# A change to a kernel

A Trainium2 kernel in Tile. Each change is traced through the code before it is run; then its result is given, and at the end why.

## The inputs

From the reference program:

~~~python
D_MODEL = 1024
BATCH = 1
SEQ = 128
DEPTH = 1
DEC_BATCH = 1
DEC_SEQ = 512
PAST_LEN = 128
GRID_W = 64
HEAD_DIM = 64
ATTN_DIM = D_MODEL // 2
N_HEADS = ATTN_DIM // HEAD_DIM
N_KV = 2
KV_GROUP = N_HEADS // N_KV
KV_DIM = N_KV * HEAD_DIM
CONV_DIM = D_MODEL - ATTN_DIM
CONV_WIDTH = 3
D_FF = -(-(8 * D_MODEL) // (3 * 256)) * 256
IN_DIM = ATTN_DIM + 2 * KV_DIM + 3 * CONV_DIM
ROT_PAIRS = HEAD_DIM // 4
ROPE_THETA = 10000.0
Q_BLOCK = 128
RMS_EPS = 1e-6
kernel_name = "hymba_diffusion_prefix_step"
_drawn_inputs = setup_inputs
def setup_inputs(seed: int = 0) -> dict:
    key = jax.random.key(seed)
    ks = jax.random.split(key, 20)
    f = jnp.float32
    nrm = lambda k, shape, s: jax.random.normal(k, shape, f) * s
    return {
        "x_prompt": nrm(ks[0], (BATCH, SEQ, D_MODEL), 1.0),
        "x_sample": nrm(ks[1], (DEC_BATCH, DEC_SEQ, D_MODEL), 1.0),
        "c": nrm(ks[2], (DEC_BATCH, D_MODEL), 1.0),
        "cache_k": nrm(ks[3], (DEC_BATCH, DEPTH, PAST_LEN, N_KV, HEAD_DIM), 1.0),
        "cache_v": nrm(ks[4], (DEC_BATCH, DEPTH, PAST_LEN, N_KV, HEAD_DIM), 1.0),
        "c_ctx": nrm(ks[5], (D_MODEL,), 1.0),
        "norm_mix": 1.0 + nrm(ks[6], (DEPTH, D_MODEL), 0.02),
        "norm_ffn": 1.0 + nrm(ks[7], (DEPTH, D_MODEL), 0.02),
        "w_ada": nrm(ks[8], (DEPTH, D_MODEL, 6 * D_MODEL), 0.5 * D_MODEL ** -0.5),
        "b_ada": nrm(ks[9], (DEPTH, 6 * D_MODEL), 0.02),
        "w_in": nrm(ks[10], (DEPTH, D_MODEL, IN_DIM), D_MODEL ** -0.5),
        "q_norm": 1.0 + nrm(ks[11], (DEPTH, HEAD_DIM), 0.02),
        "k_norm": 1.0 + nrm(ks[12], (DEPTH, HEAD_DIM), 0.02),
        "conv_w": nrm(ks[13], (DEPTH, CONV_WIDTH, CONV_DIM), CONV_WIDTH ** -0.5),
        "attn_out_norm": 1.0 + nrm(ks[14], (DEPTH, ATTN_DIM), 0.02),
        "conv_out_norm": 1.0 + nrm(ks[15], (DEPTH, CONV_DIM), 0.02),
        "w_out": nrm(ks[16], (DEPTH, D_MODEL, D_MODEL), D_MODEL ** -0.5),
        "w_gate_up": nrm(ks[17], (DEPTH, D_MODEL, 2 * D_FF), D_MODEL ** -0.5),
        "w_down": nrm(ks[18], (DEPTH, D_FF, D_MODEL), D_FF ** -0.5),
    }
def setup_inputs(seed=0):
    import zlib
    import numpy as np
    out = dict(_drawn_inputs(seed))
    spreads = {}
    factors = {'norm_mix': 2.856,
     'norm_ffn': 8.0,
     'q_norm': 8.0,
     'k_norm': 3.159,
     'attn_out_norm': 8.0,
     'conv_out_norm': 8.0}
    for name, (base, spread) in spreads.items():
        noise = np.random.default_rng([zlib.crc32(name.encode()), seed]).standard_normal(out[name].shape)
        drawn = base * np.exp(spread * noise) if base else spread * noise
        out[name] = __import__('jax').numpy.asarray(drawn.astype(out[name].dtype))
    for name, factor in factors.items():
        out[name] = (out[name] * factor).astype(out[name].dtype)
    return out
~~~

## The kernel

This version passes the check below. Parts that the changes do not touch are left out, as marked.

~~~python
import itertools
from contextlib import ExitStack
import concourse.bass as bass
import concourse.tile as tile
from concourse import mybir
from concourse.masks import make_identity
from concourse._compat import with_exitstack
F32 = mybir.dt.float32
F32R = mybir.dt.float32r
AF = mybir.ActivationFunctionType
ALU = mybir.AluOpType
AX = mybir.AxisListType
P = 128
D = 1024
KD = D // P
NL = 4
NT = 5
TOK = NT * P
CTX = 4
HD = 64
NH = 8
NKV = 2
GRP = NH // NKV
DFF = 2816
NF = DFF // P
HALF = TOK // 2
NKEY = 640
EPS = 1e-6
CG = 32
SOQ = [0, -300, -300, -300]
P1SEQ = 'm h a 0 1 2 3 4'
P1PRE = ('r0 r1 r2 x0 r3 x1 v0 x2 a0 w0 x3 m0 r4 h00 a1 q02 q01 x4 q00 m1 h01 h10 a2 q03 h11 p0 q04 c0')
XB = 3
XTE = [0, 1, 0, 1, 1, 1, 0, 1, 1, 0]
SEQ = ('k1 c0 q4 k4 C0 k0 K4 Q4 q0 a0 k2 F1 a1 t0 K0 k3 K1 o0 t1 F1 Q0 K2 o1 K3 F1 S0.0 F1 F1 S0.1 F1 q1 '
       'F1 F1 S1.0 F1 T0.0 S1.1 T0.1 F1 T0.2 O0.0 O0.1 S2.0 O0.2 T1.0 F1 T1.1 O1.0 S2.1 T1.2 F1 Q1 F1 '
       'S3.0 F1 r4 O1.1 F1 O1.2 F1 T2.0 F1 T2.1 S3.1 T2.2 F1 q2 F1 O2.0 F1 O2.1 S4.0 O2.2 T3.0 F1 T3.1 '
       'F1 S4.1 O3.0 F1 T3.2 O3.1 F1 S5.0 F1 O3.2 T4.0 F1 T4.1 S5.1 F1 F1 T4.2 O4.0 O4.1 F1 S6.0 O4.2 '
       'T5.0 F1 T5.1 S6.1 F1 O5.0 F1 O5.1 r0 T5.2 F1 F1 Q2 S7.0 O5.2 q3 T6.0 F1 T6.1 F1 O6.0 T6.2 S7.1 '
       'F1 F1 O6.1 S8.0 O6.2 F1 T7.0 F1 F1 S8.1 T7.1 O7.0 F1 F1 T7.2 S9.0 F1 O7.1 F1 O7.2 T8.0 F1 T8.1 '
       'F1 S9.1 O8.0 F1 F1 O8.1 T8.2 F1 T9.0 S10.0 O8.2 F1 T9.1 O9.0 F1 Q3 S10.1 T9.2 O9.1 r1 F1 S11.0 '
       'F1 T10.0 O9.2 F1 F1 S11.1 T10.1 F1 F1 F1 O10.0 S12.0 T10.2 O10.1 T11.0 F1 O10.2 T11.1 F1 S12.1 '
       'T11.2 O11.0 O11.1 F1 O11.2 F1 F1 T12.0 S13.0 F1 T12.1 O12.0 S13.1 F1 T12.2 F1 O12.1 r2 S14.0 '
       'T13.0 F1 F1 O12.2 T13.1 S14.1 F1 F1 O13.0 T13.2 S15.0 O13.1 F1 T14.0 O13.2 S15.1 F1 F1 F1 T14.1 '
       'O14.0 F1 F1 F1 T15.0 O14.1 T14.2 F1 T15.1 F1 F1 F1 O14.2 F1 O15.0 T15.2 F1 O15.1 O15.2')
GB = 6
SOP = [20, 0]
CPP = 50
GSP = 30
GSN = -100
BSE = 60
AOP = 9
NPLAIN = 2
DLA = 5
DTM = 3
DSP = 0
RLA = 8
RLB = 13
G2S = (0, 3)
QEV = '00001'
PPO = ''
RSP = 0
CRP = '0e'
PX = 2
DSI = 0
PT = 2
PRB = 4
PHB = 2
XP = 50
XPL = 400
GSE = 0
TAT = (0, 1)
AWB = 4
AO = 6
SOON = 640
SOW = -850
NA = [0, 1]
QTB = 3
WFB = 3
WHB = 4
AHEAD = 3
OSQ = 2
AFB = 4
LOADS = [0, 0, 0, 0, 2, 1, -1, 0, 3, 3, 2, 2]
O_Q, O_K, O_GB, O_GC, O_U = 0, 512, 768, 1280, 1792
def build(ctx, tc, x_prompt, x_sample, c, cache_k, cache_v, c_ctx, norm_mix, norm_ffn, w_ada, b_ada,
          w_in, q_norm, k_norm, conv_w, attn_out_norm, conv_out_norm, w_out, w_gate_up, w_down,
          rope_c, rope_s, o_prompt, o_sample, o_k, o_v):
    nc = tc.nc
    act, dve, pool, pe, sp = nc.scalar, nc.vector, nc.gpsimd, nc.tensor, nc.sync
    pools = {}
    where = {}
    def open_pool(name, side, names):
        g = tc.tile_pool(name=name, bufs=1, side=side, reuse_waits="tile")
        pools[name] = (g, g.__enter__())
        for n in names.split():
            where[n] = name
    def open_psum(name, bufs):
        g = tc.tile_pool(name=name, bufs=1, space=bass.MemoryType.PSUM, reuse_waits="tile")
        pools["psum"] = (g, g.__enter__())
        pbufs.clear()
        pbufs.update(bufs)
    def close_pool(name):
        pools[name][0].__exit__(None, None, None)
# ... lines 105 to 107 left out
    def T(tag, shape, dt=F32, bufs=1):
        seq[0] += 1
        return pools[where.get(tag, "A")][1].tile(list(shape), dt, tag=tag, bufs=bufs, name=f"{tag}_{seq[0]}")
    def PB(shape=(P, 512), dt=F32, tag="t"):
        seq[0] += 1
        if kept.get(tag):
            w = kept[tag].pop()
            n = 1
            for y in shape[1:]:
                n *= y
            w = w[:, :n] if tag != "s" else w
            if tag != "s" and len(shape) > 2:
                names = "abc"[:len(shape) - 1]
                w = w.rearrange("p (" + " ".join(names) + ") -> p " + " ".join(names), **dict(zip(names, shape[1:])))
            return w
        return pools["psum"][1].tile(list(shape), dt, tag=tag, bufs=pbufs[tag], name=f"p{tag}_{seq[0]}")
    def PS2():
        return PB((P, 2, 512), tag="s")
    def T2(shape, dt=F32):
        return T("t2", shape, dt, 2)
    def f32(ap):
        return ap.bitcast(F32)
    def early(n):
        return tc.high_priority(n)
    def split(hi, lo, src):
        act.activation(hi, src, AF.Copy)
        dve.tensor_tensor(lo, src, f32(hi), ALU.subtract)
    def mm3(out, lh, ll, rh, rl, start, stop, more=False):
        pe.matmul(out, lh, rh, start=start, stop=False, skip_group_check=more)
        pe.matmul(out, lh, rl, start=False, stop=False, skip_group_check=more)
        pe.matmul(out, ll, rh, start=False, stop=stop, skip_group_check=more)
    def rstd_of(ss, n, scale, extra=None, tag="rs"):
        w = ss.shape[1]
        ms = T("ms", (P, w), F32, 4)
        dve.tensor_scalar(ms, ss, scale, EPS, ALU.mult, ALU.add)
        r = T(tag, (P, w), F32, 6)
        pool.tensor_tensor(r, ms, neghalf[:, :w], ALU.pow)
        if extra is not None:
            dve.tensor_scalar_mul(r, r, extra)
        return r
    open_pool("A", "left", "")
    open_pool("F", "right", "of y oz ysum m0 g1 rs5 cp")
    open_pool("H", "right", " ".join(f"hH{k} hL{k}" for k in range(KD)))
    open_pool("B1", "left", "t2 tab selT identr ck cv")
    open_pool("B0", "left", "crow rows rows2 res x xT hF af")
    open_psum("pp1", {"t": 2, "c": 2, "s": 2})
    x_dram = [x_sample[0, t * P:(t + 1) * P, :] for t in range(NL)] + [x_prompt[0]]
# ... lines 155 to 158 left out
    wg = w_gate_up[0].rearrange("(k p) n -> p k n", p=P)
    wd = w_down[0].rearrange("(k p) n -> p k n", p=P)
    order, place, stream_at, phase = [], {}, [0], [0]
    def plan(key, src, ph=0, ring="w", gain=None):
        place[key] = len(order)
        order.append([key, src, ph, ring, gain, None])
    ops = [0]
# ... lines 166 to 184 left out
    sums = {}
    def load(e, later=False):
        key, src, ph, ring, gain, _ = e
        if ring == "op":
# ... lines 189 to 191 left out
        wf = T("aw", (P, a, b), F32, AWB) if ring == "a" else T("wf", (P, a, b), F32, WFB)
# ... lines 193 to 201 left out
    in_pre = [False]
    def load_split(e, wf):
        key, src, ph, ring, gain, _ = e
        a, b = src.shape[1], src.shape[2]
        wh = T(ring + "h", (P, a, b), F32R, WHB)
        wl = T(ring + "l", (P, a, b), F32R, WHB)
# ... lines 208 to 215 left out
        e[5] = (wh, wl)
    def load_next(later=False):
        load(order[stream_at[0]], later)
        stream_at[0] += 1
    def W(key):
        p = place[key]
        while not in_pre[0] and stream_at[0] < len(order):
            nxt = order[stream_at[0]][0][0]
            ahead = AO if nxt == "o" else AOP if nxt in ("g", "u", "op") else AHEAD
            if stream_at[0] > p + ahead or order[stream_at[0]][2] > phase[0]:
                break
            load_next()
        assert order[p][5] is not None, key
        return order[p][5]
    V_MIX, V_FFN, V_AON, V_CON, V_CW = 48, 56, 64, 68, 72
    ADA = [(2, 0), (2, 1), (3, 0), (3, 1), (4, 0), (4, 1)]
    CONV = [(off, ct) for ct in range(4) for off in (O_GC, O_U, O_GB)]
# ... lines 233 to 244 left out
        for kp in range(4):
            plan(("o", j, kp), wo[:, 2 * kp:2 * kp + 2, j * 512:(j + 1) * 512], 2 * j, "w", V_AON + 2 * kp)
    PLAIN, PRODS = ("A11", "A12", "A21", "A22"), ("A11", "S1", "S2", "A12", "S3", "S4", "A22")
    def plan_raw(f, x, ph=3):
        col = f * P + (DFF if x == "u" else 0)
        plan((x, f), wg[:, :, col:col + P], ph, "f")
    def plan_ops(f, names, ph=3):
        for x in names:
            plan(("op", f, x), None, ph, "op")
# ... lines 254 to 261 left out
    def ada1_load(k):
        out = []
        for h in range(2):
            wf = T("af", (P, 4, 2, P), F32, AFB)
            for i, col in enumerate((D + k * P, k * P)):
                sp.dma_start(wf[:, :, i], wa[:, 4 * h:4 * h + 4, col:col + P])
            out.append(wf)
            yield
        ada1[k] = out
        yield
# ... lines 272 to 285 left out
    def x_load():
        xt = T("x", (P, D), F32, NT)
        sp.dma_start(xt, x_dram[len(xs)])
        xs.append(xt)
    def ada1_next(n):
        for _ in range(n):
            next(loads, None)
# ... lines 293 to 312 left out
    def cond_mm(out, k, w):
        g = k % 4
        pe.matmul(out[CG * g:CG * (g + 1)], cp[:, k], w, start=(k < 4), stop=(k >= KD - 4), skip_group_check=True)
    vec = T("vec", (P, 84))
    nb = T("nb", (P, 2, KD))
    def vec_do():
        vps = PB((P, 64))
        pe.transpose(vps, rows, ident[:64, :64])
        dve.tensor_copy(vec[:, 0:64], vps)
        for i, (bo, no) in enumerate(((8, V_MIX), (32, V_FFN))):
            dve.scalar_tensor_tensor(nb[:, i], vec[:, bo:bo + KD], 1.0, vec[:, no:no + KD], ALU.add, ALU.mult)
    modA = [T(f"modA{i}", (P, KD, 2)) for i in range(2)]
    modB = [T(f"modB{i}", (P, KD, 2)) for i in range(2)]
    def mod_evict(i, f0, n, ps_sc, ps_sh):
        no = (V_MIX, V_FFN)[i]
        bo = (0, 24)[i]
        if ps_sc is not None:
            tmp = T("modt", (P, n, 2), F32, 2)
            dve.tensor_tensor(tmp, ps_sc, vec[:, no + f0:no + f0 + n].unsqueeze(2).to_broadcast([P, n, 2]), ALU.mult)
            dve.tensor_tensor(modA[i][:, f0:f0 + n, :], tmp,
                              nb[:, i, f0:f0 + n].unsqueeze(2).to_broadcast([P, n, 2]), ALU.add)
        if ps_sh is not None:
            dve.tensor_tensor(modB[i][:, f0:f0 + n, :], ps_sh,
                              vec[:, bo + f0:bo + f0 + n].unsqueeze(2).to_broadcast([P, n, 2]), ALU.add)
    hH = [T(f"hH{k}", (P, TOK), F32R) for k in range(KD)]
    hL = [T(f"hL{k}", (P, TOK), F32R) for k in range(KD)]
    def ada1_mm(k):
        while k not in ada1:
            ada1_next(1)
        rp = PB((P, 256), tag="c")
        for h, wf in enumerate(ada1[k]):
            for i in range(4):
                cond_mm(rp, 4 * h + i, wf[:, i].rearrange("p a b -> p (a b)"))
        res = T("res", (P, 256), F32, 2)
        dve.tensor_copy(res, rp)
        ada1[k] = res
    def ada1_mod(k):
        res = ada1.pop(k)
        mp = PB((P, 2, 1, 2))
        for i in range(2):
            pe.matmul(mp[:, i, 0], res[:, i * P:(i + 1) * P], sel[:, 0:2], start=True, stop=True)
        mod_evict(0, k, 1, mp[:, 0], mp[:, 1])
# ... lines 355 to 358 left out
        def turn(k):
            pe.transpose(tps[k // 4][:, k % 4 * P:(k % 4 + 1) * P], xs[t][:, k * P:(k + 1) * P], ident)
# ... lines 361 to 388 left out
    def x_norm(t):
        junk = T2((P, D), mybir.dt.bfloat16)
        ss = T("ss", (P, 1), F32, 6)
        act.activation(junk, xs[t], AF.Square, accum_out=ss)
        r = rstd_of(ss, 1, 1.0 / D)
        dve.tensor_scalar_mul(xs[t], xs[t], r)
    identr = T("identr", (P, P), F32R)
    def late_consts(_):
        dve.tensor_copy(identr, ident)
        for cc in range(2):
            dve.tensor_tensor(selT[:, cc], sel[:, cc:cc + 1].to_broadcast([P, P]),
                              ident[:, 2:3].to_broadcast([P, P]), ALU.add)
    qacc = []
    def q_mm(k, t):
        if not qacc:
            qa, qb = PS2(), PS2()
            qacc.extend([qa[:, 0], qa[:, 1], qb[:, 0], qb[:, 1], PB(tag="c")])
        wh, wl = W(("q", k // 2))
        s = slice(t * P, (t + 1) * P)
        mm3(qacc[t], hH[k][:, s], hL[k][:, s], wh[:, k % 2], wl[:, k % 2], k == 0, k == KD - 1)
    def vec2_do():
        vps = PB((P, 20))
        pe.transpose(vps, rows2, ident[:20, :20])
        dve.tensor_copy(vec[:, 64:84], vps)
    gain_rows = {nm: T("gn" + nm, (P, HD)) for nm in "qk"}
    def rows2_load():
        for nm, g in (("q", q_norm), ("k", k_norm)):
            pool.dma_start(gain_rows[nm], g[0].partition_broadcast(P))
        pool.dma_start(rows2[0:4, :], attn_out_norm[0].rearrange("(r q) -> r q", q=P))
        pool.dma_start(rows2[4:8, :], conv_out_norm[0].rearrange("(r q) -> r q", q=P))
        pool.dma_start(rows2[8:20, :], conv_w[0].rearrange("w (r q) -> (w r) q", q=P))
# ... lines 420 to 507 left out
    KA = T("KA", (P, NKV, 768), F32R)
    KB = T("KB", (P, NKV, 768), F32R)
    VS = T("VS", (P, 6, NKV, 2, HD), F32R)
    def k_split(k3):
        st = T("osq", (P, 2, NKV, 2, HD), F32R, OSQ)
        act.activation(st[:, 0], k3.unsqueeze(2).to_broadcast([P, NKV, 2, HD]), AF.Copy)
        dve.tensor_tensor(st[:, 1], k3.unsqueeze(2).to_broadcast([P, NKV, 2, HD]), f32(st[:, 0]), ALU.subtract)
        return st
    def k_turn(st, kt):
        tp = PB((P, 2, NKV, P), F32R)
        for i in range(2):
            for v in range(NKV):
                pe.transpose(tp[:, i, v], st[:, i, v].rearrange("p a d -> p (a d)"), identr)
        ks = slice(kt * P, (kt + 1) * P)
        act.activation(KA[:, :, ks], f32(tp[:, 0]), AF.Copy)
        dve.tensor_copy(KB[:, :, ks], f32(tp[:, 1]))
    def v_store(v3, kt):
        split(VS[:, kt, :, 0, :], VS[:, kt, :, 1, :], v3)
# ... lines 526 to 540 left out
    def q_split(t):
        o3 = head_norm(qraw[t], NH, t, 0)
        st = T("qT", (P, NH, 2, HD), F32R, QTB)
        act.activation(st[:, :, 0], o3, AF.Copy)
        dve.tensor_tensor(st[:, :, 1], o3, f32(st[:, :, 0]), ALU.subtract)
        return st
    def q_turn(st):
        q = T("qT", (P, NH, P), F32R, QTB)
        for g in range(2):
            tp = PB((P, 4, P), F32R)
            for h in range(4):
                pe.transpose(tp[:, h], st[:, 4 * g + h].rearrange("p a d -> p (a d)"), identr)
            act.activation(q[:, 4 * g:4 * g + 4], f32(tp), AF.Copy)
        return q
    g1 = [T("g1", (P, D), F32, 2) for _ in range(2)]
    PADW = 644
    yf = T("y", (P, 4, PADW - 2))
    ysum = T("ysum", (P, PADW - 2))
    CH = [(0, 384), (384, 256)]
    PIECES = [(0, slice(0, 384), slice(0, 384), slice(1, 385)),
              (1, slice(0, 128), slice(384, 512), slice(385, 513)),
              (1, slice(128, 256), slice(512, 640), slice(515, 643))]
    def conv_mm(off, ct, out):
        wh, wl = W(("conv", off, ct))
        for c0, n in CH:
            acc = PB((P, 512), tag="c")[:, :n]
            for k in range(KD):
                pe.matmul(acc, wh[:, k], hH[k][:, c0:c0 + n], start=(k == 0), stop=False)
                pe.matmul(acc, wh[:, k], hL[k][:, c0:c0 + n], start=False, stop=False)
                pe.matmul(acc, wl[:, k], hH[k][:, c0:c0 + n], start=False, stop=(k == KD - 1))
                if k in (2, 5):
                    yield
            out.append(acc)
            yield
# ... lines 575 to 577 left out
        for i, _ in enumerate(conv_mm(O_GC, ct, gps)):
# ... lines 579 to 586 left out
        for i, _ in enumerate(conv_mm(O_U, ct, ups)):
# ... lines 588 to 597 left out
        for i, _ in enumerate(conv_mm(O_GB, ct, bps)):
# ... lines 599 to 641 left out
    def ada_some(n):
        for _ in range(n):
            if next(ada_gen, 0) is None:
                yield
    rB = [None] * NT
    def conv_rms():
        sps = PB((P, NT), tag="c")
        for t in range(NT):
            c0 = t * P + (2 if t == CTX else 0)
            pe.matmul(sps[:, t:t + 1], ysum[:, c0:c0 + P], ones[:, 0:1], start=True, stop=True)
        r = rstd_of(sps, NT, 1.0 / 512, tag="rB")
        rB[:] = [r[:, t:t + 1] for t in range(NT)]
    filler = itertools.chain(*(conv_steps(ct) for ct in range(4)), ada_some(12))
    NFILL = 12 * 6 + 12
    used = [0]
    def F(n=1):
        for _ in range(n):
            if used[0] < NFILL:
                next(filler)
                used[0] += 1
    of = [None] * NT
# ... lines 663 to 689 left out
    GRPS = [(0, 1), (2, 3), (4,)]
    def att_t(u, g):
        kts = GRPS[g]
        n = len(kts)
        tp = PB((P, n, 2, P))
        for i, kt in enumerate(kts):
            for h in range(2):
                pe.transpose(tp[:, i, h], u[3][h][:, kt * P:(kt + 1) * P], ident)
        ph = T("ph", (P, 2, 2, P), F32R, PHB)[:, :n]
        pl = T("pl", (P, 2, 2, P), F32R, PHB)[:, :n]
        with early(SOON):
            split(ph, pl, tp)
        u[4].append((ph, pl))
# ... lines 703 to 708 left out
        last = g == len(GRPS) - 1
# ... lines 710 to 755 left out
    def ctx_t(v):
        tp = PB((P, GRP, P))
        for h in range(GRP):
            pe.transpose(tp[:, h], cu[v][:, h], ident)
        ph = T("ph", (P, GRP, P), F32R, PHB)
        pl = T("pl", (P, GRP, P), F32R, PHB)
        with early(SOON):
            split(ph, pl, tp)
        cu[v] = (ph, pl)
    def ctx_o(v):
        ov = PB((P, 2, 2, P), tag="o")
        w = VS[:, 0, v].rearrange("p a d -> p (a d)")
        for n, x in enumerate(cu[v]):
            pe.matmul(ov.rearrange("p a b q -> p (a b q)"), w, x.rearrange("p h q -> p (h q)"), start=(n == 0), stop=(n == 1))
        e = T2((P, 2, 2, P))
        act.activation(e, ov, AF.Copy)
        att_add(CTX, v, e)
    def att_rms(t):
        sps = PB((P, 1))
        for p in range(2):
            pe.matmul(sps, osq[t][:, p], ones[:, 0:1], start=(p == 0), stop=(p == 1))
        rA[t] = rstd_of(sps, 1, 1.0 / 512, tag="rA")
    def unit(t, v, p):
        return [t, v, p, [], [], None]
    units = [unit(t, v, p) for t in range(NL) for v in range(NKV) for p in range(2)]
    ks, qs = {}, {}
    def k_first():
        ks["c"] = k_split(ck)
        v_store(cv, 1)
    def rms_of(t):
        if t == CTX or t >= 0:
            att_rms(t)
# ... lines 788 to 804 left out
        for _ in range(1):
# ... lines 806 to 814 left out
    LO, HI = slice(0, HALF), slice(HALF, TOK)
    FPOS = [(t + 1) * P for t in range(NL)] + [0]
    x2 = [None] * NT
    x2n = {}
    TORD = [[CTX] + list(range(NL))] * 2
    def h2_turn(t):
        cc = 1 if t == CTX else 0
        for g in range(2):
            tp = PB((P, 4, P))
            for i in range(4):
                k = 4 * g + i
                pe.transpose(tp[:, i], x2n[t][:, k * P:(k + 1) * P], ident)
            for i in range(4):
                k = 4 * g + i
                with early(XPL):
                    act.activation(h2[g][:, i, FPOS[t]:FPOS[t] + P], tp[:, i], AF.Identity,
                                   bias=modB[1][:, k, cc:cc + 1], scale=modA[1][:, k, cc:cc + 1])
    def mix_half(src):
        mh = T("mH", (P, 4, P), F32R, 4)
        ml = T("mL", (P, 4, P), F32R, 4)
        split(mh, ml, src)
        return mh, ml
    g2 = [T("g2", (P, D), F32, 2) for _ in range(2)]
    B, Bsrc = {}, {}
    B, Bsrc = {}, {}
    def b_tile(name):
        w = T("gT", (P, 2, 4, HALF), F32R, 3) if name == "B12" else T(name, (P, 2, 4, HALF), F32R)
        Bsrc[name] = w
        B[name] = [(w[:, 0, i], w[:, 1, i]) for i in range(4)]
    def b_split(name, src, c0, c1):
        if name not in B:
            b_tile(name)
        w = Bsrc[name][:, :, :, c0:c1]
        with early(BSE):
            split(w[:, 0], w[:, 1], src)
    def b_lo(c0, c1):
        for x in range(2):
            b_split(f"B{x + 1}1", h2[x][:, :, c0:c1], c0, c1)
    def b_hi(c0, c1):
        for x in range(2):
            b_split(f"B{x + 1}2", h2[x][:, :, HALF + c0:HALF + c1], c0, c1)
    def b_sums():
        ta, tb = (T("cu", (P, 4, HALF), F32, 3) for _ in range(2))
        b11, b21, b12, b22 = (h2[x][:, :, y] for y in (LO, HI) for x in range(2))
        for name, out, x, y in (("T1", ta, b12, b11), ("T2", ta, b22, ta), ("T3", tb, b22, b12), ("T4", ta, b21, ta)):
            dve.tensor_tensor(out, x, y, ALU.subtract)
            b_split(name, out, 0, HALF)
    for j in range(2):
        cols = slice(j * 512, (j + 1) * 512)
# ... lines 864 to 910 left out
    st, pair, gdram, late = {}, [None, None], [], []
    gd_pool = tc.tile_pool(name="gd", bufs=1, space=bass.MemoryType.DRAM)
    gd = gd_pool.__enter__()
    def FB():
        return PB((P, 512), tag="f")
    def prod(out, f, a, b, start=True, stop=True, more=False):
        w = W(("op", f, a))
        for k in range(4):
            mm3(out[:, :HALF], w[:, 0, k], w[:, 1, k], *B[b][k], start and k == 0, stop and k == 3, more)
    def plain(f, bs, toks, between=None):
        ps = [FB(), FB()]
        for x, a in zip(ps, ("A1", "A2")):
            for i in (1, 2):
                prod(x, f, f"{a}{i}", bs[i - 1], i == 1, i == 2)
                if between and (a, i) == between[0]:
                    between[1]()
        if toks is LO:
# ... lines 928 to 934 left out
    def cu_of(f):
        if f % 2 == 0:
            pair[0] = T("cu", (P, 2, TOK), F32, 3)
        return pair[0][:, f % 2]
    def ff_out(f, cu):
        if f % 2 == 0:
            pair[1] = T("gT", (P, 2048), F32R, 3), cu
            g = pair[1][0][:, 0:768].rearrange("p (a t) -> p a t", a=2)
            src = cu[:, 0:384]
        else:
            g = pair[1][0][:, 768:2048].rearrange("p (a t) -> p a t", a=2)
            src = cu
        with early(GSP if f >= NPLAIN else GSN):
            split(g[:, 0], g[:, 1], src)
        if f % 2 == 0:
            return
        g, ca = pair[1]
        c_lo, c_hi = slice(P, 3 * P), slice(3 * P, TOK)
        s4, g4 = T("sg", (P, 4, 256)), T("gT", (P, 4, 2, 256), F32R, 3)
        with early(GSP if f >= NPLAIN else GSN):
            dve.tensor_tensor(s4[:, 0], ca[:, c_hi], cu[:, c_hi], ALU.add)
            dve.tensor_tensor(s4[:, 2], ca[:, c_lo], ca[:, c_hi], ALU.subtract)
            dve.tensor_tensor(s4[:, 1], s4[:, 0], ca[:, c_lo], ALU.subtract)
            dve.tensor_tensor(s4[:, 3], cu[:, c_lo], s4[:, 1], ALU.subtract)
            split(g4[:, :, 0], g4[:, :, 1], s4)
        d = gd.tile([P, 4096], F32, tag=f"gd{f // 2}", name=f"gd_{f // 2}")
        gdram.append(d)
        def store():
            sp.dma_start(d[:, 0:2048], f32(g))
            sp.dma_start(d[:, 2048:4096], f32(g4.rearrange("p a b t -> p (a b t)")))
        if f == NF - 1:
            late.append(store)
        else:
            store()
    def copy_of(tag, ps):
        x = T(tag, (P, HALF))
        with early(CPP):
            act.activation(x, ps[:, :HALF], AF.Copy)
        return x
    def preload(ps):
        x = FB()
        with early(CPP):
            act.activation(x[:, :HALF], ps[:, :HALF], AF.Copy)
        return x
    def ff_a(f):
        b1 = FB()
        prod(b1, f, "A11", "B11")
        st[f] = [b1, preload(b1), None, None, None]
    def ff_c(f):
        st[f][2] = FB()
        prod(st[f][2], f, "S1", "T1")
        st[f][4] = copy_of("p5", st[f][2])
    def ff_d(f):
        prod(st[f][0], f, "S2", "T2", start=False, more=True)
        st[f][3] = copy_of("u2", st[f][0])
    def ff_e(f):
        b1, b2, b3, u2, p5 = st[f]
        prod(b2, f, "A12", "B21", start=False, more=True)
        cg, cu = T("cg", (P, TOK), F32, 2), cu_of(f)
        act.activation(cg[:, LO], b2[:, :HALF], AF.Silu)
        prod(b1, f, "S3", "T3", start=False, more=True)
        b4 = preload(b1)
        dve.tensor_tensor(cu[:, HI], b1[:, :HALF], p5, ALU.add)
        prod(b3, f, "S4", "B22", start=False, more=True)
        prod(b4, f, "A22", "T4", start=False, more=True)
        dve.tensor_tensor(cu[:, LO], b4[:, :HALF], cg[:, LO], ALU.mult)
        st[f] = cg, cu, b3, u2
    def ff_end(f):
        cg, cu, b3, u2 = st.pop(f)
        dve.tensor_tensor(cg[:, HI], b3[:, :HALF], u2, ALU.add)
        act.activation(cg[:, HI], cg[:, HI], AF.Silu)
        dve.tensor_tensor(cu[:, HI], cu[:, HI], cg[:, HI], ALU.mult)
        ff_out(f, cu)
    for f in range(NF):
        if f == 0:
            plain(0, ("B11", "B21"), LO, (("A1", 2), lambda: h2_turn(TORD[1][-2])))
            b_hi(0, 192)
            phase[0] = 3
            plain(1, ("B11", "B21"), LO, (("A1", 1), lambda: h2_turn(TORD[1][-1])))
            b_hi(192, HALF)
            b_sums()
            for x in range(NPLAIN):
                plain(x, ("B12", "B22"), HI)
        elif f >= NPLAIN:
            ff_a(f)
            ff_c(f)
            if f - 1 in st:
                ff_end(f - 1)
            ff_d(f)
            ff_e(f)
    ff_end(NF - 1)
    for n in ("G", "Y2", "Y1", "GT"):
        close_pool(n)
    open_pool("DG", "left", "tt q dm bb pad")
    open_pool("DR", "left", "r11 r12 r22 r21")
    NPR = NF // 2
    LATE, RIGHT = slice(0, 512), slice(512, D)
    raws, tsum, asrc = {}, {}, [0]
    def raw(q, p):
        if (q, p) not in raws:
            f, c = 2 * p + int(q[0]) - 1, (int(q[1]) - 1) * 512
            raws[q, p] = T("r" + q, (P, 512), F32, NPR)
            sp.dma_start(raws[q, p], wd[:, f, c:c + 512])
        return raws[q, p]
    def a_read(p, where_):
        tag = "wf" if asrc[0] % 5 < 3 else "sx"
        asrc[0] += 1
        d = gdram[p]
        if where_[0] == "S":
            i = int(where_[1]) - 1
            a = T(tag, (P, 2, 256), F32R, 3 if tag == "wf" else 2)
            sp.dma_start(f32(a), d[:, 2048 + 512 * i:2560 + 512 * i].rearrange("p (a t) -> p a t", a=2))
            return a
        base, w, c0, c1 = {"11": (0, 384, 0, 384), "1c": (0, 384, 0, 128), "12": (768, 640, 0, 384), "22": (768, 640, 384, 640)}[where_]
        a = T(tag, (P, 2, c1 - c0), F32R, 3 if tag == "wf" else 2)
        sp.dma_start(f32(a), d[:, base:base + 2 * w].rearrange("p (a t) -> p a t", a=2)[:, :, c0:c1])
        return a
    def sum_of(name, p):
        if name in ("T3", "T2"):
            if name == "T3":
                tsum[p] = T("tt", (P, 512), F32, NPR)
                dve.tensor_tensor(tsum[p], raw("22", p), raw("12", p), ALU.subtract)
            else:
                dve.tensor_tensor(tsum[p], tsum[p], raw("11", p), ALU.add)
            return tsum[p]
        x, y = (raw("12", p), raw("11", p)) if name == "T1" else (raw("21", p), tsum[p])
        dve.tensor_tensor(y, x, y, ALU.subtract)
        return y
    def b_op(name, p):
        src = raw(name[1:], p) if name[0] == "B" else sum_of(name, p)
        w = T(("wh", "wl")[ops[0] % 2], (P, 2, 512), F32R, WHB)
        ops[0] += 1
        split(w[:, 0], w[:, 1], src)
        return w
    sp_order = tc.manual_schedule(engines={mybir.EngineType.SP})
    sp_order.__enter__()
    STAGES = [("B11", "11"), ("B12", "1c"), ("T3", "S3"), ("B21", "12"), ("T2", "S2"), ("T1", "S1"), ("T4", "22"), ("B22", "S4")]
    dsteps = [(i, p) for i in range(len(STAGES)) for p in range(NPR)]
    made, gone = {}, [0]
    raw_order = [(x, p) for x in ("11", "12", "22", "21") for p in range(NPR)]
    def get(n):
        while raw_order and 4 * NPR - len(raw_order) < RLA + n * RLB // 10:
            raw(*raw_order.pop(0))
        for k in range(n, min(gone[0] + DLA, len(dsteps))):
            if k not in made:
                i, p = dsteps[k]
                with early(DSP):
                    a = a_read(p, STAGES[i][1])
                    c = None
                    if i == len(STAGES) - 1:
                        c = T("r11", (P, 2, P), F32R, NPR)
                        sp.dma_start(f32(c), gdram[p][:, 768:2048].rearrange("p (a t) -> p a t", a=2)[:, :, 0:P])
                    made[k] = a, b_op(STAGES[i][0], p), c
        if late:
            late.pop()()
        return made[n]
    def dmm(ps, l, r, first, last, c0=0, n=512):
        for a, (x, y) in enumerate(((0, 0), (0, 1), (1, 0))):
            for c in range(0, n, 256):
                pe.matmul(ps[:, c:c + 256], l[:, x], r[:, y, c0 + c:c0 + c + 256], start=first and a == 0 and c == 0,
                          stop=last and a == 2, skip_group_check=True)
    def g2_step(j, kp):
        w = T("x2n", (P, 2, 512), F32, 2)
        col = 5 * D + j * 512
        sp.dma_start(w, wa[:, 2 * kp:2 * kp + 2, col:col + 512])
        if kp == 0:
            g2acc[0] = T("bb", (P, 2, 512))
        for i in range(2):
            k = 2 * kp + i
            for cc in range(2):
                g = g2acc[0][:, cc]
                if k == 0:
                    dve.tensor_scalar_mul(g, w[:, i], cs[:, k, cc:cc + 1])
                else:
                    dve.scalar_tensor_tensor(g, w[:, i], cs[:, k, cc:cc + 1], g, ALU.mult, ALU.add)
    def g2_out(j):
        cols = slice(j * 512, (j + 1) * 512)
        bb = T("x2n", (P, 512), F32, 2)
        sp.dma_start(bb, b_ada[0, 5 * D + j * 512:5 * D + (j + 1) * 512].partition_broadcast(P))
        for cc in range(2):
            ps = PB()
            pe.matmul(ps, ones, g2acc[0][:, cc], start=True, stop=True)
            dve.tensor_tensor(g2[cc][:, cols], ps, bb, ALU.add)
    g2acc = [None]
    def settle(t, cols, ps, extra=None):
        n = cols.stop - cols.start
        cc = 1 if t == CTX else 0
        dm = T("dm", (P, 512), F32, 2)[:, :n]
        if extra is not None:
            dve.tensor_tensor(dm, ps, extra, ALU.add)
            ps = dm
        dve.tensor_tensor(dm, ps, g2[cc][:, cols], ALU.mult)
        dve.tensor_tensor(x2[t][:, cols], dm, x2[t][:, cols], ALU.add)
        sp.dma_start(o_dram[t][:, cols], x2[t][:, cols])
    X, Q, CX = [FB(), FB()], [FB(), FB()], [FB(), FB()]
    q7 = T("q", (P, 2, 512))
    def stage(i, jobs, end=None):
        cut = NPR - DTM
        for p in range(cut):
            a, b, c = get(i * NPR + p)
            for ps, fn, first, last, done in jobs:
                dmm(ps, fn(a, c), b, first and p == 0, False)
            gone[0] += 1
            if i in G2S and p % 2 == 0:
                g2_step(G2S.index(i), p // 2)
        if i in G2S:
            g2_out(G2S.index(i))
        tail = [get(i * NPR + p) for p in range(cut, NPR)]
        for n, (ps, fn, first, last, done) in enumerate(jobs):
            halves = ((0, 512),) if not (end and n == len(jobs) - 1) else ((0, 256), (256, 256))
            for c0, w in halves:
                for p, (a, b, c) in enumerate(tail):
                    dmm(ps[:, c0:], fn(a, c), b, False, last and p == DTM - 1, c0, w)
                if done:
                    done(c0, w)
        gone[0] += DTM
    def tok(n, base=0):
        return lambda a, c: a[:, :, base + n * P:base + (n + 1) * P]
    def copy(dst, src):
        with early(CPP):
            act.activation(dst, src, AF.Copy)
    def to(t, ps, col, extra=None):
        return lambda c0, w: settle(t, slice(col + c0, col + c0 + w), ps[:, c0:c0 + w], extra)
    stage(0, [(X[n], tok(n, P), True, True, None) for n in range(2)] + [(CX[0], tok(0), True, False, None)])
    stage(1, [(CX[1], tok(0), True, False, None)])
    stage(2, [(Q[n], tok(n), True, True, lambda c0, w, n=n: (copy(q7[:, n], Q[n]), copy(Q[n], X[n]))) for n in range(2)])
    stage(3, [(CX[0], tok(0), False, True, to(CTX, CX[0], 0))] + [(Q[n], tok(n, P), False, True, to(n, Q[n], 0)) for n in range(2)])
    stage(4, [(X[n], tok(n), False, True, lambda c0, w, n=n: copy(Q[n], X[n])) for n in range(2)])
    stage(5, [(Q[n], tok(n), False, True, to(2 + n, Q[n], 512, q7[:, n])) for n in range(2)])
    stage(6, [(X[n], tok(n), False, True, to(2 + n, X[n], 0, q7[:, n])) for n in range(2)])
    stage(7, [(CX[1], lambda a, c: c, False, True, to(CTX, CX[1], 512))] + [(Q[n], tok(n), False, True, to(n, Q[n], 512)) for n in range(2)], True)
    sp_order.__exit__(None, None, None)
    pe_order.__exit__(None, None, None)
    for n in ("psum", "DR", "DG", "X", "A"):
        close_pool(n)
    gd_pool.__exit__(None, None, None)
tile_hymba = with_exitstack(build)
_INS = ["x_prompt", "x_sample", "c", "cache_k", "cache_v", "c_ctx", "norm_mix", "norm_ffn", "w_ada", "b_ada",
        "w_in", "q_norm", "k_norm", "conv_w", "attn_out_norm", "conv_out_norm", "w_out", "w_gate_up", "w_down"]
_OUTS = [((1, 128, 1024), "float32"), ((1, 512, 1024), "float32"),
         ((1, 1, 128, 2, 64), "float32"), ((1, 1, 128, 2, 64), "float32")]
def _rope_constants():
    import numpy as np
    tok = np.arange(512)
    inv = (1.0 / (np.float32(10000.0) ** (np.arange(16, dtype=np.float32) / np.float32(16)))).astype(np.float32)
    cos = np.zeros((512, 2, 2, 16), np.float32)
    sin = np.zeros((512, 2, 2, 16), np.float32)
    for a, pos in enumerate((tok // 64, tok % 64)):
        ang = pos.astype(np.float32)[:, None] * inv
        cos[:, a, 0] = cos[:, a, 1] = np.cos(ang)
        sin[:, a, 0] = -np.sin(ang)
        sin[:, a, 1] = np.sin(ang)
    return cos.reshape(512, 64), sin.reshape(512, 64)
def kernel(**inputs):
    import numpy as _np
    import concourse.bacc as _bacc
    import concourse.tile as _tile
    from concourse import mybir as _mybir
    from concourse.bass_utils import run_bass_kernel_spmd as _run
    nc = _bacc.Bacc("TRN2", target_bir_lowering=False, num_devices=1, dynamic_dma_scratch_size=4096)
    arrays, args = {}, []
    for name in _INS:
# ... lines 1197 to 1200 left out
    for name, a in arrays.items():
        args.append(nc.dram_tensor(name, a.shape, _mybir.dt.from_np(a.dtype), kind="ExternalInput").ap())
    for i, (shape, dtype) in enumerate(_OUTS):
        dt = _mybir.dt.from_np(_np.dtype(dtype))
        args.append(nc.dram_tensor(f"out_{i}_dram", shape, dt, kind="ExternalOutput").ap())
    with _tile.TileContext(nc) as tc:
        tile_hymba(tc, *args)
    r = _run(nc, [arrays], core_ids=[0])
    return tuple(r.results[0][f"out_{i}_dram"] for i in range(len(_OUTS)))
~~~

## The check

Each version is built for the chip and then run in the instruction-level simulator with its race detector on. The run must end, and the outputs must be finite and agree with the reference within bounds. A version can fail by a data race, a semaphore race, a deadlock, NaN or inf, wrong values, a read of memory that it has not written, or a refusal by the build. The simulator fills memory that was never written with NaN and refuses most reads of bytes that still belong to an earlier tile. Tile gives a tile its slot at its first write; tiles of one tag take their slots in the order in which the code first writes them, while other ready work may be reordered; a deadlock over slots is found when the kernel is built. The race detector takes semaphore waits and drains, with what follows from them, as order. Queue order serves between TensorE's matmuls and transposes, except in the row-tile case below; on another engine it does not order a compute instruction's write after an earlier compute instruction's read, whatever the distance. It also counts as data races, when nothing orders them, two engines on one PSUM bank and 32-partition quadrant, reads included; two matmuls from different row tiles of one tiling mode into one bank and quadrant; and two Pool instructions in which different Q7 cores both read or both write the same 16 partitions, the cores being counted from each operand's start partition. A wait on an engine's compute instruction covers its earlier compute instructions. Most reads of SBUF or PSUM bytes last written under another tensor's name are refused, padding included.

## Change 1, to the kernel above

~~~diff
--- before.py
+++ after.py
@@ -51,12 +51,12 @@
 BSE = 60
 AOP = 9
 NPLAIN = 2
-DLA = 5
 DTM = 3
-DSP = 0
-RLA = 8
+AD = 4
+RLA = 4
 RLB = 13
-G2S = (0, 3)
+G2S = [(0, 2), (0, 5), (0, 8), (1, 2), (3, 1), (3, 4), (3, 7), (3, 10)]
+G2O = [(2, 2), (4, 4)]
 QEV = '00001'
 PPO = ''
 RSP = 0
@@ -1025,75 +1025,59 @@
     ff_end(NF - 1)
     for n in ("G", "Y2", "Y1", "GT"):
         close_pool(n)
-    open_pool("DG", "left", "tt q dm bb pad")
-    open_pool("DR", "left", "r11 r12 r22 r21")
+    open_pool("DG", "left", "cp1 cp5 cu2 dm bb ad")
+    open_pool("DR", "left", "fa fb")
     NPR = NF // 2
-    LATE, RIGHT = slice(0, 512), slice(512, D)
-    raws, tsum, asrc = {}, {}, [0]
+    raws, asrc, ops2 = {}, [0], [0]
     def raw(q, p):
-        if (q, p) not in raws:
-            f, c = 2 * p + int(q[0]) - 1, (int(q[1]) - 1) * 512
-            raws[q, p] = T("r" + q, (P, 512), F32, NPR)
-            sp.dma_start(raws[q, p], wd[:, f, c:c + 512])
-        return raws[q, p]
-    def a_read(p, where_):
-        tag = "wf" if asrc[0] % 5 < 3 else "sx"
+        x = q[0]
+        if (x, p) not in raws:
+            raws[x, p] = T("f" + "ab"[int(x) - 1], (P, D), F32, NPR)
+            if x == "1":
+                sp.dma_start(raws[x, p], wd[:, 2 * p])
+        if x == "2" and (q, p) not in raws:
+            raws[q, p] = None
+            c = (int(q[1]) - 1) * 512
+            sp.dma_start(raws[x, p][:, c:c + 512], wd[:, 2 * p + 1, c:c + 512])
+        c = (int(q[1]) - 1) * 512
+        return raws[x, p][:, c:c + 512]
+    SRC = [("wf", 3), ("sx", 2), ("ad", AD)]
+    SEQ_A = [t for t, n in SRC for _ in range(n)]
+    def a_read(p, name):
+        tag = SEQ_A[asrc[0] % len(SEQ_A)]
         asrc[0] += 1
         d = gdram[p]
-        if where_[0] == "S":
-            i = int(where_[1]) - 1
-            a = T(tag, (P, 2, 256), F32R, 3 if tag == "wf" else 2)
-            sp.dma_start(f32(a), d[:, 2048 + 512 * i:2560 + 512 * i].rearrange("p (a t) -> p a t", a=2))
-            return a
-        base, w, c0, c1 = {"11": (0, 384, 0, 384), "1c": (0, 384, 0, 128), "12": (768, 640, 0, 384), "22": (768, 640, 384, 640)}[where_]
-        a = T(tag, (P, 2, c1 - c0), F32R, 3 if tag == "wf" else 2)
-        sp.dma_start(f32(a), d[:, base:base + 2 * w].rearrange("p (a t) -> p a t", a=2)[:, :, c0:c1])
+        if name[0] == "S":
+            i = int(name[1]) - 1
+            src = d[:, 2048 + 512 * i:2560 + 512 * i].rearrange("p (a t) -> p a t", a=2)
+        else:
+            base, w, c0, c1 = {"11": (0, 384, 0, 384), "12": (768, 640, 0, 384), "22": (768, 640, 384, 640)}[name]
+            src = d[:, base:base + 2 * w].rearrange("p (a t) -> p a t", a=2)[:, :, c0:c1]
+        a = T(tag, (P, 2, src.shape[2]), F32R, dict(SRC)[tag])
+        sp.dma_start(f32(a), src)
         return a
-    def sum_of(name, p):
-        if name in ("T3", "T2"):
-            if name == "T3":
-                tsum[p] = T("tt", (P, 512), F32, NPR)
-                dve.tensor_tensor(tsum[p], raw("22", p), raw("12", p), ALU.subtract)
-            else:
-                dve.tensor_tensor(tsum[p], tsum[p], raw("11", p), ALU.add)
-            return tsum[p]
-        x, y = (raw("12", p), raw("11", p)) if name == "T1" else (raw("21", p), tsum[p])
+    def ctx_read(p):
+        c = T("x2n", (P, 2, P), F32R, 2)
+        sp.dma_start(f32(c), gdram[p][:, 768:2048].rearrange("p (a t) -> p a t", a=2)[:, :, 0:P])
+        return c
+    def b_sum(name, p):
+        x, y = {"T1": ("12", "11"), "T2": ("22", "11"), "T3": ("22", "12"), "T4": ("21", "11")}[name]
+        x, y = raw(x, p), raw(y, p)
         dve.tensor_tensor(y, x, y, ALU.subtract)
-        return y
     def b_op(name, p):
-        src = raw(name[1:], p) if name[0] == "B" else sum_of(name, p)
-        w = T(("wh", "wl")[ops[0] % 2], (P, 2, 512), F32R, WHB)
-        ops[0] += 1
+        src = raw(name[1:] if name[0] == "B" else "12" if name == "T3" else "11", p)
+        w = T(("wh", "wl")[ops2[0] % 2], (P, 2, 512), F32R, WHB)
+        ops2[0] += 1
         split(w[:, 0], w[:, 1], src)
         return w
-    sp_order = tc.manual_schedule(engines={mybir.EngineType.SP})
-    sp_order.__enter__()
-    STAGES = [("B11", "11"), ("B12", "1c"), ("T3", "S3"), ("B21", "12"), ("T2", "S2"), ("T1", "S1"), ("T4", "22"), ("B22", "S4")]
-    dsteps = [(i, p) for i in range(len(STAGES)) for p in range(NPR)]
-    made, gone = {}, [0]
-    raw_order = [(x, p) for x in ("11", "12", "22", "21") for p in range(NPR)]
-    def get(n):
-        while raw_order and 4 * NPR - len(raw_order) < RLA + n * RLB // 10:
-            raw(*raw_order.pop(0))
-        for k in range(n, min(gone[0] + DLA, len(dsteps))):
-            if k not in made:
-                i, p = dsteps[k]
-                with early(DSP):
-                    a = a_read(p, STAGES[i][1])
-                    c = None
-                    if i == len(STAGES) - 1:
-                        c = T("r11", (P, 2, P), F32R, NPR)
-                        sp.dma_start(f32(c), gdram[p][:, 768:2048].rearrange("p (a t) -> p a t", a=2)[:, :, 0:P])
-                    made[k] = a, b_op(STAGES[i][0], p), c
-        if late:
-            late.pop()()
-        return made[n]
     def dmm(ps, l, r, first, last, c0=0, n=512):
         for a, (x, y) in enumerate(((0, 0), (0, 1), (1, 0))):
             for c in range(0, n, 256):
                 pe.matmul(ps[:, c:c + 256], l[:, x], r[:, y, c0 + c:c0 + c + 256], start=first and a == 0 and c == 0,
                           stop=last and a == 2, skip_group_check=True)
-    def g2_step(j, kp):
+    g2acc = [None]
+    def g2_step(n):
+        j, kp = n // 4, n % 4
         w = T("x2n", (P, 2, 512), F32, 2)
         col = 5 * D + j * 512
         sp.dma_start(w, wa[:, 2 * kp:2 * kp + 2, col:col + 512])
@@ -1115,10 +1099,10 @@
             ps = PB()
             pe.matmul(ps, ones, g2acc[0][:, cc], start=True, stop=True)
             dve.tensor_tensor(g2[cc][:, cols], ps, bb, ALU.add)
-    g2acc = [None]
-    def settle(t, cols, ps, extra=None):
-        n = cols.stop - cols.start
+    def settle(t, c0, ps, extra=None):
+        n = ps.shape[1]
         cc = 1 if t == CTX else 0
+        cols = slice(c0, c0 + n)
         dm = T("dm", (P, 512), F32, 2)[:, :n]
         if extra is not None:
             dve.tensor_tensor(dm, ps, extra, ALU.add)
@@ -1126,43 +1110,91 @@
         dve.tensor_tensor(dm, ps, g2[cc][:, cols], ALU.mult)
         dve.tensor_tensor(x2[t][:, cols], dm, x2[t][:, cols], ALU.add)
         sp.dma_start(o_dram[t][:, cols], x2[t][:, cols])
-    X, Q, CX = [FB(), FB()], [FB(), FB()], [FB(), FB()]
-    q7 = T("q", (P, 2, 512))
-    def stage(i, jobs, end=None):
-        cut = NPR - DTM
+    def keep(tag, pss):
+        c = T(tag, (P, 2, 512))
+        for n in range(2):
+            with early(CPP):
+                act.activation(c[:, n], pss[n], AF.Copy)
+        return c
+    X, V, CX = [FB(), FB()], [FB(), FB()], [FB(), FB()]
+    Y = []
+    def tok(n):
+        return lambda a, c: a[:, :, n * P:(n + 1) * P]
+    STAGES = [("11", ("B11", "B12"), [(X, 0, tok(1), 0, 1, 1), (X, 1, tok(2), 0, 1, 1), (CX, 0, tok(0), 0, 1, 0), (CX, 1, tok(0), 1, 1, 0)]),
+              ("S1", ("T1",), [(V, 0, tok(0), 0, 1, 0), (V, 1, tok(1), 0, 1, 0)]),
+              ("S2", ("T2",), [(X, 0, tok(0), 0, 0, 1), (X, 1, tok(1), 0, 0, 1)]),
+              ("12", ("B21",), [(Y, 0, tok(1), 0, 1, 1), (Y, 1, tok(2), 0, 1, 1), (CX, 0, tok(0), 0, 0, 1)]),
+              ("S3", ("T3",), [(X, 0, tok(0), 0, 0, 1), (X, 1, tok(1), 0, 0, 1)]),
+              ("S4", ("B22",), [(V, 0, tok(0), 0, 0, 1), (V, 1, tok(1), 0, 0, 1), (CX, 1, lambda a, c: c, 0, 0, 1)]),
+              ("22", ("T4",), [(X, 0, tok(0), 0, 0, 1), (X, 1, tok(1), 0, 0, 1)])]
+    dsteps = [(i, p) for i in range(len(STAGES)) for p in range(NPR)]
+    raw_order = [("11", p) for p in range(NPR)] + [("22", p) for p in range(NPR)] + [("21", p) for p in range(NPR)]
+    made, gone, mops, rused, g2n = {}, [0], [0], [0], [0]
+    def ahead():
+        while raw_order and rused[0] < RLA + gone[0] * RLB // 10:
+            raw(*raw_order.pop(0))
+            rused[0] += 1
+        k = len(made)
+        while k < len(dsteps) and k < gone[0] + len(SEQ_A):
+            i, p = dsteps[k]
+            n = len(STAGES[i][1])
+            if mops[0] - sum(len(STAGES[dsteps[m][0]][1]) for m in range(gone[0])) + n > 2 * WHB - 1:
+                break
+            c = ctx_read(p) if i == 5 else None
+            made[k] = [a_read(p, STAGES[i][0]), [], c]
+            for x in STAGES[i][1]:
+                made[k][1].append(b_op(x, p))
+            for at, name in SUMS:
+                if at == i:
+                    b_sum(name, p)
+            mops[0] += n
+            k += 1
+            if late:
+                late.pop()()
+    SUMS = [(0, "T1"), (1, "T2"), (3, "T3"), (2, "T4")]
+    sp_order = tc.manual_schedule(engines={mybir.EngineType.SP})
+    sp_order.__enter__()
+    for i, (_, _, jobs) in enumerate(STAGES):
+        if i == 3:
+            Y.extend((FB(), FB()))
+        last = i == len(STAGES) - 1
+        cut = NPR - DTM if last else NPR
         for p in range(cut):
-            a, b, c = get(i * NPR + p)
-            for ps, fn, first, last, done in jobs:
-                dmm(ps, fn(a, c), b, first and p == 0, False)
+            ahead()
+            a, bs, c = made[i * NPR + p]
+            for bank, n, fn, o, first, fin in jobs:
+                dmm(bank[n], fn(a, c), bs[o], bool(first) and p == 0, bool(fin) and p == NPR - 1)
             gone[0] += 1
-            if i in G2S and p % 2 == 0:
-                g2_step(G2S.index(i), p // 2)
-        if i in G2S:
-            g2_out(G2S.index(i))
-        tail = [get(i * NPR + p) for p in range(cut, NPR)]
-        for n, (ps, fn, first, last, done) in enumerate(jobs):
-            halves = ((0, 512),) if not (end and n == len(jobs) - 1) else ((0, 256), (256, 256))
-            for c0, w in halves:
-                for p, (a, b, c) in enumerate(tail):
-                    dmm(ps[:, c0:], fn(a, c), b, False, last and p == DTM - 1, c0, w)
-                if done:
-                    done(c0, w)
-        gone[0] += DTM
-    def tok(n, base=0):
-        return lambda a, c: a[:, :, base + n * P:base + (n + 1) * P]
-    def copy(dst, src):
-        with early(CPP):
-            act.activation(dst, src, AF.Copy)
-    def to(t, ps, col, extra=None):
-        return lambda c0, w: settle(t, slice(col + c0, col + c0 + w), ps[:, c0:c0 + w], extra)
-    stage(0, [(X[n], tok(n, P), True, True, None) for n in range(2)] + [(CX[0], tok(0), True, False, None)])
-    stage(1, [(CX[1], tok(0), True, False, None)])
-    stage(2, [(Q[n], tok(n), True, True, lambda c0, w, n=n: (copy(q7[:, n], Q[n]), copy(Q[n], X[n]))) for n in range(2)])
-    stage(3, [(CX[0], tok(0), False, True, to(CTX, CX[0], 0))] + [(Q[n], tok(n, P), False, True, to(n, Q[n], 0)) for n in range(2)])
-    stage(4, [(X[n], tok(n), False, True, lambda c0, w, n=n: copy(Q[n], X[n])) for n in range(2)])
-    stage(5, [(Q[n], tok(n), False, True, to(2 + n, Q[n], 512, q7[:, n])) for n in range(2)])
-    stage(6, [(X[n], tok(n), False, True, to(2 + n, X[n], 0, q7[:, n])) for n in range(2)])
-    stage(7, [(CX[1], lambda a, c: c, False, True, to(CTX, CX[1], 512))] + [(Q[n], tok(n), False, True, to(n, Q[n], 512)) for n in range(2)], True)
+            if g2n[0] < 8 and (i, p) in G2S:
+                g2_step(g2n[0])
+                g2n[0] += 1
+            if (i, p) in G2O:
+                g2_out(G2O.index((i, p)))
+        if i == 0:
+            p1 = keep("cp1", X)
+        elif i == 1:
+            p5 = keep("cp5", V)
+        elif i == 2:
+            u2 = keep("cu2", X)
+        elif i == 3:
+            settle(CTX, 0, CX[0])
+            for n in range(2):
+                settle(n, 0, Y[n], p1[:, n])
+        elif i == 4:
+            for n in range(2):
+                settle(2 + n, 512, X[n], p5[:, n])
+        elif i == 5:
+            for n in range(2):
+                settle(n, 512, V[n], u2[:, n])
+            settle(CTX, 512, CX[1])
+        else:
+            ahead()
+            for bank, n, fn, o, first, fin in jobs:
+                for c0, w in ((0, 512),) if n == 0 else ((0, 256), (256, 256)):
+                    for p in range(cut, NPR):
+                        a, bs, c = made[i * NPR + p]
+                        dmm(bank[n][:, c0:], fn(a, c), bs[o], False, p == NPR - 1, c0, w)
+                    settle(2 + n, c0, bank[n][:, c0:c0 + w])
     sp_order.__exit__(None, None, None)
     pe_order.__exit__(None, None, None)
     for n in ("psum", "DR", "DG", "X", "A"):
~~~

### Trace

1. The diff, hunk by hunk.
 - Constants: `DLA` and `DSP` go. `AD = 4` is new, `RLA` is 4, `G2S` becomes eight (stage, step) pairs, and `G2O` is new.
 - Pools: DG holds `cp1 cp5 cu2 dm bb ad`; DR holds `fa fb`.
 - `raw`: whole 1024-wide rows in `fa`/`fb`.
 - `a_read`: rotates `wf`×3, `sx`×2, `ad`×4. `ctx_read` uses `x2n`, bufs 2.
 - `b_sum`/`b_op`: sums are made in place in the raw tiles.
 - `get`, `tt`, `q` and `late` in `get` go. `g2_step(n)` and `settle(t, c0, ps, extra)` change signature.
 - `keep` copies two banks. X, V and CX take six `FB()` tiles; Y takes two more at stage 3.
 - A new seven-stage table, `ahead` and main loop replace the eight `stage` calls.

2. Is the algebra right? `s4` holds S1=A21+A22, S2=S1-A11, S3=A11-A21, S4=A12-S2.
 - `T1` leaves B12-B11 in raw 11. `T2` leaves B22-T1 there. `T4` leaves B21-T2, the negative of Winograd's T4. `T3` leaves B22-B12 in raw 12.
 - C11 = Y+p1. C22 = X after stages 0, 2 and 4, plus p5. C12 = V (S1·T1+S4·B22) + u2. C21 = X plus A22·(B21-T2).
 - Context: CX[0] takes B11 then B21; CX[1] takes B12 then B22.
 All four match, so no wrong value arises here.

3. Are raw halves overwritten too early? For p=0: stage 0 splits 11 and 12, then T1 replaces 11. Stage 1 splits T1, then T2 replaces it. Stage 2 splits T2, then T4 replaces it. Stage 3 splits 21, then T3 replaces 12. Stages 4, 5 and 6 read 12, 22 and 11. Each overwrite follows the last split of the old value, and Tile tracks it.

4. Is any raw half read unwritten? `raw("12", p)` uses the full-row load made for x == "1". `raw("22", p)` and `raw("21", p)` each issue a half-row DMA at first mention, under keys `(q, p)` distinct from `("2", p)`. Every read half has its DMA.

5. Is there space? Old DG: `tt` 11·2048=22528, `q` 4096, `dm` 4096, `bb` 4096, in all 34816 bytes. New: three copies 12288, `dm` 4096, `bb` 4096, `ad` 4·3072=12288, in all 32768. DR was 44·2048=90112 and is 22·4096=90112. It does not grow.

6. Can the SP order lock on the delayed store? The first `ahead` issues four `fa` loads (4·4096=16384 bytes, the same span as eight `r11` tiles), then `a_read(0)`, then `late.pop()()`. Could `fa` land on the `gT` tiles that this store must still read? DG's 32768 bytes exceed the three `gT` slots (3·10240=30720), if GT sits at that base; the pool openings are left out. Nothing printed shows a cycle. Step k=10, the first reader of the last pair, comes well after the store.

7. Do the operand rings lock?
 - Stage 0 uses two weights a step, so the first `ahead` makes k=0,1,2 (6 live; 8 > 7 stops). Eight wh/wl slots suffice.
 - The a ring has nine slots and k < gone+9, so tile k follows step k-9, already issued.
 - `ctx_read` has two slots: k=55 and 56 load early, and k=57 waits for step 55's matmul, whose DMAs are ahead on SP. Stores behind it are not needed by PE. The g2 bias at (4,4) takes its `x2n` before k=55.
 No cycle results.

8. Is g2 ready in time? j=0 steps run at (0,2),(0,5),(0,8),(1,2), with output at (2,2) before the stage 3 settles. j=1 steps are the four at stage 3, with output at (4,4) before the stage 4 settle. This closes.

9. V is copied by `keep("cp5", V)` after stage 1 with no `stop`, because its last flag is 0. PSUM in the Trainium skill says `last_mm` has no effect on hardware and that a synchronised partial read is allowed. The matmuls carry `skip_group_check=True`. X in stage 2 continues without `start`, so its bits stay set and it accumulates.

10. Which banks are live at stage 3? X[0] and X[1] were written in stage 0 and are used again in stages 4 and 6. V[0] and V[1] date from stage 1 and are used in stage 5. CX[0] dates from stage 0 and is written in stage 3 itself. CX[1] dates from stage 0 and is used in stage 5. All six are live, each one 512-fp32 bank.
 `Y.extend((FB(), FB()))` asks for two more of tag `f`, first written at stage 3, p=0. That makes eight tiles of tag `f` live at once.

11. Does PSUM hold that? PSUM in the Trainium skill gives 8 banks of 2 KiB per partition. The same PSUM pool also serves `ps = PB()` in `g2_out`, tag `t`, and `h2_turn` used `PB((P, 4, P))` earlier in this phase. Slots of a tag belong to it through `bufs=pbufs[tag]`, so with one `t` bank there are at most seven `f` slots, and with two there are six. The old code fitted by reusing Q: `copy(q7[:, n], Q[n]), copy(Q[n], X[n])` kept `f` at six live tiles. The diff does not alter any `open_psum`.

12. Is there an escape? `PB` can pop a tile from `kept`. The lines that fill it, and those that open this PSUM pool, are left out. A kept tile of another tag still occupies that tag's bank. Eight `f` slots, with every `t` request served from them, would work, and no printed line shows that.

13. What does Y's wait do? PE is under `pe_order`, a fixed order. With six `f` slots Y[0]'s first matmul waits for a release among X, V and CX. CX[0]'s last matmul, `(CX, 0, tok(0), 0, 0, 1)`, is at stage 3 after Y's; V's are at stage 5 and X's at stage 6. All stand behind Y on PE. With seven slots Y[0] fits and Y[1] waits the same way. Neither wait can end. This is a slot cycle found while scheduling.

14. Weighing: algebra, raw tiles, rings and SBUF totals close. The delayed store and the unseen PSUM sizes leave some doubt. The strongest fault is the demand for eight `f` banks beside a `t` bank, met at the first write of Y on every schedule. The forecast is a deadlock over PSUM slots at build time.

Verdict before the run: it deadlocks (chance of passing: 23 in 100).

### Result

The version deadlocked.

~~~text
DeadlockException: Deadlock detected!
Tile wh_1448_7935 (needed by I-7936, InstActivation from kernel.py::133) is waiting for a slot of tag 'wh' of pool 'A' (bufs=4); all of that tag's slots are held by wh_1427_7767, wh_1431_7803, wh_1435_7839, wh_1442_7880.
Tile pf_1439_7876 (needed by I-7884, InstMatmult from kernel.py::1076) is waiting for a slot of tag 'f' of pool 'pp4' (bufs=6); all of that tag's slots are held by pf_1311_6974, pf_1312_6975, pf_1313_6976, pf_1314_6977, pf_1315_6978, pf_1316_6979.
Tile wl_1450_7959 (needed by I-7960, InstActivation from kernel.py::133) is waiting for a slot of tag 'wl' of pool 'A' (bufs=4); all of that tag's slots are held by wl_1429_7785, wl_1433_7821, wl_1437_7857, wl_1444_7904.
Tile ad_1449_7957 (needed by I-7958, InstDMACopy from kernel.py::1057) is waiting for a slot of tag 'ad' of pool 'DG' (bufs=4); all of that tag's slots are held by ad_1426_7765, ad_1428_7783, ad_1430_7801, ad_1447_7933.
If the tiles on a line above must be live at the same time, raise bufs= for their tag or give some of them another tag.
  line 1238, in kernel: with _tile.TileContext(nc) as tc:
~~~

## Trying a fix

Step 13 found this: `pf_1439` is Y[0], and `pf_1311` to `pf_1316`, the X, V and CX banks, hold all six `f` slots. The `wh`, `wl` and `ad` waits follow. V, already copied to `cp5`, can lend its banks if stage 5 restarts it and `p5` joins `u2`.

~~~diff
--- before.py
+++ after.py
@@ -1122,9 +1122,9 @@
         return lambda a, c: a[:, :, n * P:(n + 1) * P]
     STAGES = [("11", ("B11", "B12"), [(X, 0, tok(1), 0, 1, 1), (X, 1, tok(2), 0, 1, 1), (CX, 0, tok(0), 0, 1, 0), (CX, 1, tok(0), 1, 1, 0)]),
-              ("S1", ("T1",), [(V, 0, tok(0), 0, 1, 0), (V, 1, tok(1), 0, 1, 0)]),
+              ("S1", ("T1",), [(V, 0, tok(0), 0, 1, 1), (V, 1, tok(1), 0, 1, 1)]),
               ("S2", ("T2",), [(X, 0, tok(0), 0, 0, 1), (X, 1, tok(1), 0, 0, 1)]),
               ("12", ("B21",), [(Y, 0, tok(1), 0, 1, 1), (Y, 1, tok(2), 0, 1, 1), (CX, 0, tok(0), 0, 0, 1)]),
               ("S3", ("T3",), [(X, 0, tok(0), 0, 0, 1), (X, 1, tok(1), 0, 0, 1)]),
-              ("S4", ("B22",), [(V, 0, tok(0), 0, 0, 1), (V, 1, tok(1), 0, 0, 1), (CX, 1, lambda a, c: c, 0, 0, 1)]),
+              ("S4", ("B22",), [(V, 0, tok(0), 0, 1, 1), (V, 1, tok(1), 0, 1, 1), (CX, 1, lambda a, c: c, 0, 0, 1)]),
               ("22", ("T4",), [(X, 0, tok(0), 0, 0, 1), (X, 1, tok(1), 0, 0, 1)])]
     dsteps = [(i, p) for i in range(len(STAGES)) for p in range(NPR)]
@@ -1157,5 +1157,5 @@
     for i, (_, _, jobs) in enumerate(STAGES):
         if i == 3:
-            Y.extend((FB(), FB()))
+            Y.extend(V)
         last = i == len(STAGES) - 1
         cut = NPR - DTM if last else NPR
@@ -1177,4 +1177,5 @@
         elif i == 2:
             u2 = keep("cu2", X)
+            dve.tensor_tensor(u2, u2, p5, ALU.add)
         elif i == 3:
             settle(CTX, 0, CX[0])
~~~

Tag `f` stays at six tiles. Stage 3 overwrites V after the `cp5` copies, and stage 5 restarts it after the stage 3 settles; Tile tracks both orders. C12 becomes S4·B22 plus the sum of `u2` and `p5`, the same value. No SBUF is added. Stages 4 to 6, with the two-slot `x2n` reads on the fixed SP order, were hidden by the deadlock; their rings recount as closing, so a pass is likely. Chance of passing: 84 in 100.

The patched version passed the check.

The pass confirms that six `f` tiles suffice and that stages 4 to 6, as patched, hold no second fault that the check finds; the patched version was not run on a chip. It cures the cycle and keeps the change. Y's matmuls now wait for the `cp5` copies, and stage 5's for the settles of Y. C12 is the same up to rounding. By the code, adding `p5` in stage 5's settle would give the same sum, but that was not run. The changed stop flags of stage 1 were not tested alone.

## Why change 1 failed

The deciding rule is that a slot frees only after its tile's last use: on a fixed PE order, when all of the tag's slots are held, a first write that stands before the last matmul of every holder can never get a slot. The tag's size comes from the message, the order from the job table. The earlier kernel drew only six tiles and reused `Q` through `copy(Q[n], X[n])`. Its `Q` banks were first written part-way too, at stage 2, but it never needed a seventh slot.

On a chip. The build stops while the instructions are being ordered, so no program exists and nothing reaches a chip.

The trace in hindsight. The forecast was right. Steps 10, 11 and 13 decided it: six live `f` tiles, two more wanted, and the releases behind Y in PE order. Steps 11 and 12 rested on left-out lines for the size of tag `f`; the message settles it, and the six-slot case of step 13 is the one that occurs. Step 7's rings do fill in the message, but only behind the stopped PE. The patched version keeps the raw tiles, the read-ahead and the delayed store as traced in steps 3 to 8, so its pass settles the doubt of step 6 too: the build found no cycle there. It alters the V and C12 part of step 2 and the missing `stop` of step 9, so it does not test those two as they stood.

To carry over. When a change adds accumulators part-way through a fixed PE order, count the live tiles of that PSUM tag at the new first write against its bufs, and check whether each holder's last use comes after that write or waits for PE work that does.
